# A change to a kernel

A Trainium2 kernel in raw Bass. Each change is traced through the code before it is run; then its result is given, and at the end why.

## The inputs

From the reference program:

~~~python
D_MODEL = 1024
BATCH = 1
SEQ = 128
DEPTH = 2
DEC_BATCH = 1
DEC_SEQ = 128
PAST_LEN = 128
GRID_W = 64
HEAD_DIM = 128
N_Q_HEADS = 8
N_KV_HEADS = 2
WINDOW = 128
BLOCK = 128
ROPE_BASE = 10000.0
DN_HEADS = 8
DN_DK = 128
DN_DV = 128
DN_CONV = 5
DN_CHUNK = 64
D_FF = 2816
N_EXPERTS = 8
TOP_K = 2
D_EXPERT = 3584
N_DENSE = (DEPTH + 1) // 2
N_MOE = DEPTH // 2
EPS = 1e-6
NEG_INF = -1e30
Q_W = N_Q_HEADS * HEAD_DIM
KV_W = N_KV_HEADS * HEAD_DIM
DN_KW = DN_HEADS * DN_DK
DN_VW = DN_HEADS * DN_DV
DN_QKV = 2 * DN_KW + DN_VW
SPLITS = (Q_W, KV_W, KV_W, DN_QKV, DN_VW, 2 * DN_HEADS, 2 * DN_HEADS, D_MODEL, D_MODEL)
IN_W = sum(SPLITS)
kernel_name = "hybrid_diffusion_swa_deltanet_prefix_ctx"
F32 = jnp.float32
_drawn_inputs = setup_inputs
def setup_inputs(seed: int = 0) -> dict:
    key = jax.random.key(seed)
    keys = jax.random.split(key, 64)
    counter = [0]
    def nxt():
        counter[0] += 1
        return keys[counter[0] - 1]
    def rnd(shape, scale):
        return jax.random.normal(nxt(), shape, F32) * scale
    d = {}
    d['x_prompt'] = rnd((BATCH, SEQ, D_MODEL), 1.0)
    d['x_sample'] = rnd((DEC_BATCH, DEC_SEQ, D_MODEL), 1.0)
    d['c'] = rnd((DEC_BATCH, D_MODEL), 1.0)
    for l in range(DEPTH):
        d['cache_k_l%d' % l] = rnd((DEC_BATCH, PAST_LEN, N_KV_HEADS, HEAD_DIM), 1.0)
        d['cache_v_l%d' % l] = rnd((DEC_BATCH, PAST_LEN, N_KV_HEADS, HEAD_DIM), 1.0)
        d['state_delta_l%d' % l] = rnd((DEC_BATCH, 2, DN_HEADS, DN_DK, DN_DV), 0.5)
    d['c_ctx'] = rnd((D_MODEL,), 1.0)
    d['w_ada'] = rnd((DEPTH, D_MODEL, 6 * D_MODEL), 0.5 * D_MODEL ** -0.5)
    d['b_ada'] = rnd((DEPTH, 6 * D_MODEL), 0.02)
    d['norm_g'] = 1.0 + rnd((DEPTH, 4, D_MODEL), 0.02)
    d['w_in'] = rnd((DEPTH, D_MODEL, IN_W), D_MODEL ** -0.5)
    d['attn_sink'] = rnd((DEPTH, N_Q_HEADS), 0.5)
    d['conv_w'] = rnd((DEPTH, DN_CONV, DN_QKV), DN_CONV ** -0.5)
    d['dn_a_log'] = jnp.log(jax.random.uniform(nxt(), (DEPTH, 2, DN_HEADS), F32, 1.0, 16.0))
    dt = jnp.exp(jax.random.uniform(nxt(), (DEPTH, 2, DN_HEADS), F32, float(np.log(1e-3)), float(np.log(1e-1))))
    d['dn_dt_bias'] = dt + jnp.log(-jnp.expm1(-dt))
    d['dn_norm_g'] = 1.0 + rnd((DEPTH, DN_DV), 0.02)
    d['w_pa'] = rnd((DEPTH, Q_W, D_MODEL), Q_W ** -0.5)
    d['w_pb'] = rnd((DEPTH, DN_VW, D_MODEL), DN_VW ** -0.5)
    d['w_o'] = rnd((DEPTH, D_MODEL, D_MODEL), D_MODEL ** -0.5)
    d['w_ff_gate'] = rnd((N_DENSE, D_MODEL, D_FF), D_MODEL ** -0.5)
    d['w_ff_up'] = rnd((N_DENSE, D_MODEL, D_FF), D_MODEL ** -0.5)
    d['w_ff_down'] = rnd((N_DENSE, D_FF, D_MODEL), D_FF ** -0.5)
    d['w_router'] = rnd((N_MOE, D_MODEL, N_EXPERTS), D_MODEL ** -0.5)
    d['w_e_gate'] = rnd((N_MOE, N_EXPERTS, D_MODEL, D_EXPERT), D_MODEL ** -0.5)
    d['w_e_up'] = rnd((N_MOE, N_EXPERTS, D_MODEL, D_EXPERT), D_MODEL ** -0.5)
    d['w_e_down'] = rnd((N_MOE, N_EXPERTS, D_EXPERT, D_MODEL), D_EXPERT ** -0.5)
    return d
def setup_inputs(seed=0):
    import zlib
    import numpy as np
    out = dict(_drawn_inputs(seed))
    spreads = {}
    factors = {}
    for name, (base, spread) in spreads.items():
        noise = np.random.default_rng([zlib.crc32(name.encode()), seed]).standard_normal(out[name].shape)
        drawn = base * np.exp(spread * noise) if base else spread * noise
        out[name] = __import__('jax').numpy.asarray(drawn.astype(out[name].dtype))
    for name, factor in factors.items():
        out[name] = (out[name] * factor).astype(out[name].dtype)
    return out
~~~

## The kernel

This version passes the check below. Parts that the changes do not touch are left out, as marked.

~~~python
from contextlib import ExitStack
import numpy as np
import concourse.bass as bass
from concourse import mybir
F32 = mybir.dt.float32
F32R = mybir.dt.float32r
I32 = mybir.dt.int32
ACT = mybir.ActivationFunctionType
ALU = mybir.AluOpType
AX_X = mybir.AxisListType.X
P = 128
G = 2
D = 1024
KC = D // P
# ... lines 15 to 20 left out
QKV_CH = 3 * DH
DFF = 2816
NEXP = 8
DEXP = 3584
# ... lines 25 to 31 left out
WRING = 3
LOOP = 12
LEVELS = 7
FF_STEPS = DFF // 256
FB = DEXP // 512
EXTRA = 3
# ... lines 38 to 43 left out
K_ROPE = K_ONE + P
K_IOTA = K_ROPE + 128
K_SEL = K_IOTA + 256
K_ALL = K_SEL + 2 * P
PAIRS = [0, 4, 1, 5, 2, 6, 3, 7, 8, 9, 10, 11]
def constants():
# ... lines 50 to 58 left out
    for n in range(LEVELS):
        s = 1 << n
        same = (r // (2 * s)) == (k // (2 * s))
        low = same & (r % (2 * s) >= s) & (k % (2 * s) < s)
# ... lines 63 to 76 left out
        self.sem, self.iters, self.off = sem, iters, {}
# ... lines 78 to 84 left out
    def at(self, name, l=0, i=0):
        return i * self.per + ((l * self.iters + 1) * self.per + self.off[name])
class Order:
    def __init__(self, steps):
        self.s, self.n = steps, 0
    def inc(self, ins, name):
        self.n += 1
        lo = 0
        for k, v in self.s.off.items():
            if lo < self.n <= v:
                assert k == name, (k, name)
            lo = v
        ins.then_inc(self.s.sem, 1)
        if self.n == self.s.per:
            self.n = 0
def program(nc, A):
    ctx = ExitStack()
    with ctx:
        def sb(name, shape, dt=F32):
            return ctx.enter_context(nc.sbuf_tensor(name, shape, dt))
        def sem(name):
            return ctx.enter_context(nc.semaphore(name))
        def steps(name, iters, names):
            return Steps(sem(name), iters, names)
        ring = sb("ring", [P, RING, UNIT])
        con = sb("con", [P, K_ALL])
# ... lines 111 to 118 left out
        ps = ctx.enter_context(nc.psum_tensor("ps", [P, 8, 512], F32))
        with nc.sbuf_tensor("bT", [P, 2, KC, G * P], F32R) as bT:
# ... lines 121 to 124 left out
        hT = turn_.enter_context(nc.sbuf_tensor("hT", [P, 2, KC, G * P], F32R))
        fT = turn_.enter_context(nc.sbuf_tensor("fT", [P, 2, 2, 4, P], F32R))
        turn_.close()
        dnx = sb("dnx", [P, WRING * 2 * UNIT + 2 * 2048 + 2048])
        def cut(t, at, shape):
            n = 1
            for k in shape:
                n *= k
            flat = t[:, at:at + n]
            names = "abcd"[:len(shape)]
            if len(shape) == 1:
                return flat
            return flat.rearrange("p (%s) -> p %s" % (" ".join(names), " ".join(names)),
                                  **{names[j]: shape[j] for j in range(len(shape))})
# ... lines 139 to 146 left out
        at = [0]
        def slot(shape):
# ... lines 149 to 155 left out
        ET = slot((2, G, P))
# ... lines 157 to 171 left out
        at[0] = 0
# ... lines 173 to 180 left out
        ngr = cut(qreg, 0, (2, D))
        sqj = cut(hreg, 0, (D,))
        tokf = tok[:, :, :].rearrange("p g c -> p (g c)")
        f_hs = [cut(tokf, 512 * s, (512,)) for s in range(2)]
# ... lines 185 to 191 stand in the diff
        def col(n):
            sm[0] += n
            assert sm[0] <= 1024
# ... lines 195 to 200 left out
        ga = [col(32).rearrange("p (g c) -> p g c", g=G) for _ in range(5)]
# ... lines 202 to 209 left out
        am = [[col(2) for _ in range(7)] for _ in range(2)]
        cwr = sb("cwr", [P, P])
        dng = sb("dng", [P, P])
# ... lines 213 to 219 stand in the diff
        rcol = [cut(tokf, 8192 + 2 * j, (G, 1)) for j in range(8)]
        ready = [sem("unit_ready%d" % j) for j in range(RING)]
        unit_used = sem("unit_used")
# ... lines 223 to 231 left out
        init_a = steps("init_act", 1, ["cond"])
        init_p = steps("init_pe", 1, ["condT"])
        init_v = steps("init_dve", 1, ["half", "condT"])
        lay_g = steps("layer_pool", 1, [("pads", 2)])
        cnd_a = steps("cond_act", 1, ["hi"])
        cnd_v = steps("cond_dve", 1, ["lo"])
        ada_v = steps("ada_dve", 1, [("row", 12), ("mod", 4)])
        rms_a = steps("rms_act", 4, [("ss", 2)])
        rms_v = steps("rms_dve", 4, ["ms"])
        rms_g = steps("rms_pool", 4, ["rstd"])
        nrm_p = steps("norm_pe", 2, ["bc0", "bc1", "t00", "t01", "t10", "t11"])
        nrm_v = steps("norm_dve", 2, ["a0", "h0", "a1", "h1", "l00", "l01", "l10", "l11"])
        nrm_a = steps("norm_act", 2, ["e00", "e01", "e10", "e11"])
        evac = steps("proj_evac", 1, ["b%d" % j for j in range(12)] + ["t%d" % j for j in range(9)])
        gat_p = steps("gates_pe", 1, ["ba", "cw", "gc"])
        gat_v = steps("gates_dve", 1, ["cw", "ba", "a", "na", "e1", "sp", "g0", "gcol", "gcs", "kd",
                                       "gc", "egc", "negc", "ekd", "b1", "rb", "beta"])
        gat_a = steps("gates_act", 1, ["eb", "ea", "el", "ln", ("ex", 2)])
        cnv_v = steps("conv_dve", QKV_CH // 2, ["t%d%d" % (j, s) for j in range(TAPS) for s in range(2)])
        cnv_a = steps("conv_act", QKV_CH // 2, ["s0", "s1"])
        nl_a = steps("gate_act", 1, ["sig"])
        nl_v = steps("gate_dve", 1, ["z"])
        l2_g = steps("l2_pool", 4, ["sq0", "sq1", "pw"])
        l2_p = steps("l2_pe", 4, ["ss", "bc0", "bc1"])
# ... lines 256 to 260 left out
        dn_p = steps("dn_pe", 4, both(["tr%d", "G%d", "gr%d", "m%d"])
# ... lines 262 to 266 left out
        dn_a = steps("dn_act", 4, both(["tok%d", "ET%d"]) + [x for v in lv for x in both(["E%d_%%d" % v])]
                     + both([("VN%d", 4), "Sf%d", ("sq%d", 2)]))
        rp_v = steps("rope_dve", 1, ["m0", "m1", "m2", "m3", "x1", "x2"])
        kt_p = steps("keys_pe", 1, ["k"])
        kt_a = steps("keys_act", 1, ["k", "o"])
        at_g = steps("attn_pool", 4, both(["q%d"]))
        at_p = steps("attn_pe", 4, both(["qt%d", "sc%d", "pt%d", "pv%d"]))
        at_v = steps("attn_dve", 4, both([("mx%d", 2), "mm%d", "nm%d", "sd%d", "dn%d", "rc%d", ("o%d", 2)]))
        at_a = steps("attn_act", 4, both(["qe%d", ("P%d", 2), "se%d", "pe%d"]))
        out_p = steps("out_pe", 1, ["tr%d" % j for j in range(8)] + ["mt%d" % j for j in range(4)])
        out_a = steps("out_act", 1, ["ev%d" % j for j in range(8)] + ["me%d" % j for j in range(4)])
        out_v = steps("out_dve", 1, ["lv%d" % j for j in range(8)] + [("ga", 4), ("gb", 4), ("m", 2)] + ["ml%d" % j for j in range(4)] + [("y", 2)])
        res_p = steps("resid_pe", 2, ["gb"])
        res_v = steps("resid_dve", 2, [("t", 2), ("x", 2)])
        ff_a = steps("ff_act", FF_STEPS, [("si", 2)])
        ff_h = steps("ff_hidden", FF_STEPS, ["he"])
        ff_v = steps("ff_dve", FF_STEPS, [("mu", 2)])
        ff_l = steps("ff_low", FF_STEPS, ["hl"])
        ff_p = steps("ff_pe", FF_STEPS, ["ht"])
        ffe_v = steps("ff_end", 1, [("y", 2)])
        rt_p = steps("router_pe", 1, ["lg", "pos"])
        rt_v = steps("router_dve", 1, ["lg", "m1", "e1", ("c1", 2), "f1", "l2", "m2", "e2", ("c2", 2), "f2",
                                       "mk", "d", "x1", "rc", "w2", "a1", "a2", "cmb", "pos", "acc",
# ... lines 290 to 305 stand in the diff
        u_proj = [u + U_ADA for u in u_ada]
        u_out = [u + U_PROJ for u in u_proj]
        u_ff = u_out[0] + U_OUT
        u_moe = u_out[1] + U_OUT
# ... lines 310 to 313 left out
        def wait_used(eng, u, i=0):
            eng.wait_ge(unit_used, i * LOOP + (u + 1 + WRING))
        def high(act, u, i=0):
            act.wait_ge(ready[u % RING], i * (16 * LOOP // RING) + (16 * (u // RING) + 16))
            wait_used(act, u - WRING, i)
            act.activation(part(u, 0), unit(u), ACT.Copy).then_inc(unit_hi, 1)
        def low(dve, u, i=0):
            dve.wait_ge(unit_hi, i * LOOP + (u + 1))
            dve.tensor_tensor(part(u, 1), unit(u), part(u, 0).bitcast(F32), ALU.subtract).then_inc(unit_lo, 1)
        def wait_hi(pe, u, i=0):
            pe.wait_ge(unit_hi, i * LOOP + (u + 1))
        def wait_lo(eng, u, i=0):
# ... lines 326 to 333 stand in the diff
            for x in range(EXTRA):
                with eng.If(n > x):
                    e = eng.value_load(over_tab[0:1, x:x + 1], min_val=0, max_val=NEXP - 1)
                    body(e, x)
# ... lines 338 to 342 left out
        def _(sp):
# ... lines 344 to 350 left out
            sp.sem_inc(unit_used, WRING)
            sp.sem_inc(unit_lo, RING)
            for l in range(DEPTH):
# ... lines 354 to 392 left out
                else:
                    def expert(e, u, i=0):
                        we = [A[n][0, bass.ds(e, 1)].rearrange("e (k p) n -> (e k) p n", p=P)
                              for n in ("w_e_gate", "w_e_up")]
                        wd = A["w_e_down"][0, bass.ds(e, 1)].rearrange("e (f k p) n -> (e f) p k n", p=P, k=2)
                        for f in range(FB + 1):
                            if f < FB:
                                for w in we:
                                    for h in range(2):
                                        rows(u, w, 4 * h, 512 * f, i)
                                        u += 1
                            if f > 0:
                                for h in range(2):
                                    load(u, wd[2 * (f - 1) + h], unit(u).rearrange("p (k n) -> p k n", k=2), i)
                                    u += 1
# ... lines 408 to 412 left out
        def _(pool):
# ... lines 414 to 429 left out
            for l in range(DEPTH):
# ... lines 431 to 461 left out
                with pool.Fori(0, 4) as i:
# ... lines 463 to 479 left out
                    for s in range(2):
                        pool.wait_ge(dn_v.sem, dn_v.at("AI%d" % s, l, i))
                        pool.wait_ge(s_lev, 16 * (l + 1))
                        pool.wait_ge(dn_p.sem, dn_p.at("V%d" % s, l, i - 1))
# ... lines 484 to 487 left out
                    for s in range(2):
                        pool.wait_ge(dn_v.sem, dn_v.at("ms%d" % s, l, i))
                        dg.inc(pool.tensor_tensor(ors[s], oss[s], mhalf[:, 0:2], ALU.pow), "rs%d" % s)
                        pool.wait_ge(dn_a.sem, dn_a.at("Sf%d" % s, l, i))
                        pool.dma_start(A["s_out%d" % l][0, :, bass.ds(i * 2 + s, 1)].rearrange("d h k v -> k (d h) v"),
                                       sfo[s]).then_inc(s_state[s], 16)
                with pool.Fori(0, 4) as i:
                    for s in range(2):
# ... lines 496 to 498 left out
                        pool.wait_ge(at_p.sem, at_p.at("qt%d" % s, l, i - 1))
                        ag.inc(pool.tensor_copy(qst[s], tok[:, :, bass.ds(i * P + 4 * P * s, P)]), "q%d" % s)
                pool.wait_ge(evac.sem, evac.at("t2", l))
# ... lines 502 to 511 left out
                pool.dma_start(A["y_out%d" % g][0], xt[:, g, :]).then_inc(s_out, 16)
            pool.wait_ge(s_out, 32 * DEPTH + 32)
        @block.scalar
# ... lines 515 to 521 stand in the diff
            def ss_(l, k, src, ready_):
                for g in range(G):
                    ready_(g)
                    if g or l or k:
                        act.wait_ge(rms_a.sem, rms_a.at("ss", l, k) - 2 + g)
                    orr.inc(AC(sqj, src(g), ACT.Square, accum_out=ss[:, g:g + 1]), "ss")
            def norm_(l, n):
                for g in range(G):
                    for h in range(2):
                        act.wait_ge(nrm_p.sem, nrm_p.at("t%d%d" % (g, h), l, n))
                        onr.inc(AC(hT[:, 0, 4 * h:4 * h + 4, g * P:(g + 1) * P],
                                   ps[:, 4 * g + h, :].rearrange("p (k t) -> p k t", k=4), ACT.Copy), "e%d%d" % (g, h))
            for l in range(DEPTH):
# ... lines 535 to 620 left out
                with act.Fori(0, 4) as i:
# ... lines 622 to 635 left out
                    for s in range(2):
                        act.wait_ge(at_p.sem, at_p.at("pt%d" % s, l, i))
                        act.wait_ge(at_p.sem, at_p.at("pv%d" % s, l, i - 1))
                        oat.inc(AC(prT[s], ps[:, 4 * s + 2, 0:384].rearrange("p (a b) -> p a b", a=3), ACT.Copy), "pe%d" % s)
                for j in range(8):
                    b, g, h = j // 4, j // 2 % 2, j % 2
                    act.wait_ge(out_p.sem, out_p.at("tr%d" % j, l))
# ... lines 643 to 646 left out
                for j in range(4):
                    g, h = j // 2, j % 2
                    act.wait_ge(out_p.sem, out_p.at("mt%d" % j, l))
# ... lines 650 to 656 left out
                if l == 0:
                    def silus(f, first=False):
                        if first:
                            wait_used(act, u_ff + 1)
                        else:
                            act.wait_ge(unit_used, f * 3 + (u_ff + 1 + WRING))
                        act.wait_ge(ff_v.sem, ff_v.at("mu", 0, f - 1))
                        for g in range(G):
                            off.inc(AC(f_hs[0][:, 256 * g:256 * g + 256], ps[:, g, 0:256], ACT.Silu), "si")
                    def hiddenT(f, s):
                        act.wait_ge(ff_p.sem, ff_p.at("ht", 0, f))
                        ofh.inc(AC(fT[:, s, 0].rearrange("p a b -> p (a b)"), ps[:, 2 + s, :], ACT.Copy), "he")
                    high(act, u_ff)
                    high(act, u_ff + 1)
# ... lines 671 to 728 stand in the diff
            pe.wait_ge(init_a.sem, init_a.at("cond"))
            for k in range(KC):
                ins = tr(ps[:, 0, 2 * k:2 * k + 2], condS[:, k * P:(k + 1) * P], 2)
            oi.inc(ins, "condT")
            pe.wait_ge(init_v.sem, init_v.at("condT"))
            def used(ins):
                ins.then_inc(unit_used, 1)
            def prod(u, i, outs, wide=512):
                wait_hi(pe, u, i)
                for x in range(2):
                    for o, hi, lo, c, first, _ in outs:
                        mm(o, (hi, lo)[x], part(u, 0)[:, c:c + wide], start=(first and x == 0), stop=False)
                wait_lo(pe, u, i)
                for o, hi, lo, c, _, last in outs:
                    ins = mm(o, hi, part(u, 1)[:, c:c + wide], start=False, stop=last)
                used(ins)
# ... lines 745 to 761 left out
            for l in range(DEPTH):
# ... lines 763 to 988 left out
                def gate_rows(n):
                    for g in range(G):
                        ins = bcast(2 * g, (2, 5)[n], g)
                    ore.inc(ins, "gb")
                gate_rows(0)
# ... lines 994 to 1024 stand in the diff
                        for k in range(KC):
                            for x in range(2):
                                ins = mm(ps[:, 0, NEXP * g:NEXP * (g + 1)], hT[:, x, k, g * P:(g + 1) * P].bitcast(F32), wr[:, k, :],
                                         start=(k + x == 0), stop=(k == KC - 1 and x == 1))
                    ort.inc(ins, "lg")
                    pe.wait_ge(rt_v.sem, rt_v.at("mk"))
                    before = con[:, K_STR:K_STR + P]
                    mk = rt[6]
                    mm(ps[:, 1, 0:8], before, mk[:, 0], start=True, stop=True)
                    mm(ps[:, 1, 8:16], before, mk[:, 1], start=True, stop=False)
                    mm(ps[:, 1, 8:16], ones, mk[:, 0], start=False, stop=True)
# ... lines 1036 to 1090 stand in the diff
            oi.inc(dve.memset(mhalf, -0.5), "half")
            dve.wait_ge(init_p.sem, init_p.at("condT"))
            oi.inc(CP(condT, ps[:, 0, 0:16].rearrange("p (k c) -> p k c", c=2)), "condT")
            def ms_(l, k):
                dve.wait_ge(rms_a.sem, rms_a.at("ss", l, k))
# ... lines 1096 to 1101 left out
            def norm_(l, n):
                ms_(l, 2 * n)
                dve.wait_ge(rms_g.sem, rms_g.at("rstd", l, 2 * n))
                for g in range(G):
                    dve.wait_ge(nrm_p.sem, nrm_p.at("bc%d" % g, l, n))
# ... lines 1107 to 1111 left out
                for g in range(G):
                    for h in range(2):
                        dve.wait_ge(nrm_a.sem, nrm_a.at("e%d%d" % (g, h), l, n))
                        onr.inc(rest(hT, h, g, 4 * g + h), "l%d%d" % (g, h))
            def resid(l, n):
                ms_(l, 2 * n + 1)
                dve.wait_ge(rms_g.sem, rms_g.at("rstd", l, 2 * n + 1))
                dve.wait_ge(res_p.sem, res_p.at("gb", l, n))
# ... lines 1120 to 1125 left out
            for l in range(DEPTH):
# ... lines 1127 to 1376 left out
                for j in range(4):
                    dve.wait_ge(out_a.sem, out_a.at("me%d" % j, l))
# ... lines 1379 to 1386 left out
                if l == 0:
                    def hidden(s, f, first=False):
                        dve.wait_ge(ff_a.sem, ff_a.at("si", 0, f))
                        for g in range(G):
                            off.inc(TT(f_hid[s][:, 256 * g:256 * g + 256], f_hs[0][:, 256 * g:256 * g + 256], ps[:, g, 256:512], ALU.mult), "mu")
                    dve.wait_ge(s_out, 32 * (l + 1))
                    def hl(f, s):
                        dve.wait_ge(ff_h.sem, ff_h.at("he", 0, f))
                        ofl.inc(TT(fT[:, s, 1].rearrange("p a b -> p (a b)"), ps[:, 2 + s, :],
                                   fT[:, s, 0].rearrange("p a b -> p (a b)").bitcast(F32), ALU.subtract), "hl")
                    low(dve, u_ff)
                    low(dve, u_ff + 1)
# ... lines 1399 to 1416 stand in the diff
                    wait_used(dve, u_ff + U_FF - 1)
                    for g in range(G):
                        ofe.inc(CP(y_sb[:, g, :], ps[:, 4 + 2 * g:6 + 2 * g, :].rearrange("p b c -> p (b c)")), "y")
                else:
                    lg, e1, c1, f1, l2, e2, mk, f2, c2, a1, a2, cmb = rt
                    m1, m2, dd, ex, x1_, rc, w2, _ = rcol
                    pos = cut(tokf, 8220, (24,))
                    dve.wait_ge(rt_p.sem, rt_p.at("lg"))
# ... lines 1425 to 1444 left out
                    dve.wait_ge(rt_a.sem, rt_a.at("ex"))
# ... lines 1446 to 1451 left out
                    dve.wait_ge(rt_p.sem, rt_p.at("pos"))
# ... lines 1453 to 1456 left out
                    seen = cut(tokf, 8280, (1,))
                    r(TS(ov, pos[:, 16:24], P + 0.5, None, ALU.is_gt), "ov")
                    r(dve.tensor_tensor_scan(cum, con[:, K_ONE:K_ONE + NEXP], ov, 0.0, ALU.mult, ALU.add), "cum")
                    r(TT(ovi, ov, con[:, K_IOTA:K_IOTA + NEXP], ALU.mult), "ovi")
                    for j in range(EXTRA):
                        r(STT(eq, cum, float(j + 1), ovi, ALU.is_equal, ALU.mult), "eq%d" % j)
# ... lines 1463 to 1516 stand in the diff
_W = ["w_ada", "b_ada", "norm_g", "w_in", "attn_sink", "conv_w", "dn_a_log", "dn_dt_bias", "dn_norm_g", "w_pa", "w_pb",
      "w_o", "w_ff_gate", "w_ff_up", "w_ff_down", "w_router", "w_e_gate", "w_e_up", "w_e_down", "x_prompt", "x_sample",
      "c", "c_ctx"]
_LAYER = {"cache_k%d": "cache_k_l%d", "cache_v%d": "cache_v_l%d", "state%d": "state_delta_l%d"}
def kernel(**inputs):
# ... lines 1522 to 1534 left out
    con, lev = constants()
# ... lines 1536 to 1550 left out
~~~

## The check

Each version is built for the chip and then run in the instruction-level simulator with its race detector on. The run must end, and the outputs must be finite and agree with the reference within bounds. A version can fail by a data race, a semaphore race, a deadlock, NaN or inf, wrong values, a read of memory that it has not written, or a refusal by the build. The simulator fills memory that was never written with NaN and refuses most reads of bytes that still belong to an earlier tile.

## Change 1, to the kernel above

~~~diff
--- before.py
+++ after.py
@@ -185,7 +185,7 @@
         f_hid = [cut(tokf, 1024 + 512 * s, (512,)) for s in range(2)]
         sel = cut(tokf, 4096, (G, P))
         selc = cut(tokf, 4352, (G, P))
-        selT = cut(tokf, 4608, (G, P))
+        selT = [cut(tokf, 2048 + 256 * s, (G, P)) for s in range(2)]
         ye = cut(tokf, 4864, (D,))
         f_acc = cut(tokf, 5888, (G, D))
         sm = [0]
@@ -213,7 +213,8 @@
         cond = hreg[0:2, 0:D]
         condS = hreg[0:2, D:2 * D]
         condR = [hT[:, x].rearrange("p a b -> p (a b)")[:, 0:KC * P].rearrange("p (k m) -> p k m", k=KC) for x in range(2)]
-        hTe = [hT[:, x].rearrange("p a b -> p (a b)")[:, 0:KC * P].rearrange("p (k m) -> p k m", k=KC) for x in range(2)]
+        hTe = [[hT[:, x].rearrange("p a b -> p (a b)")[:, s * D:(s + 1) * D].rearrange("p (k m) -> p k m", k=KC) for x in range(2)]
+               for s in range(2)]
         wr = sb("wr", [P, KC, NEXP])
         over_tab = sb("over_tab", [P, EXTRA + 1], I32)
         rt = [cut(tokf, 8000 + 16 * j, (G, NEXP)) for j in range(12)]
@@ -290,16 +291,19 @@
                                        "ov", "cum", "ovi"] + [x % j for j in range(EXTRA) for x in ("eq%d", "id%d")]
                      + ["n", "tab"])
         rt_a = steps("router_act", 1, ["ex"])
-        moe_v = steps("moe_dve", NEXP + EXTRA, [("sel", 2), ("selc", 2), "selT", "gl0", "gl1"]
-                      + ["mu0"] + [x for f in range(1, FB) for x in ("hl%d" % (f - 1), "mu%d" % f)] + ["hl%d" % (FB - 1)]
-                      + ["ye", ("add", 2), "done"])
-        moe_a = steps("moe_act", NEXP + EXTRA, ["ge0", "ge1", "si0"]
-                      + [x for f in range(1, FB) for x in ("he%d" % (f - 1), "si%d" % f)] + ["he%d" % (FB - 1)])
-        moe_p = steps("moe_pe", NEXP + EXTRA, ["sct", "ga0", "ga1"] + ["ht%d" % f for f in range(FB)] + ["sc0", "sc1"])
+        N = NEXP + EXTRA
+        moe_v = steps("moe_dve", N, ["mu0"] + [x for f in range(1, FB) for x in ("hl%d" % (f - 1), "mu%d" % f)] + ["hl%d" % (FB - 1)])
+        moe_a = steps("moe_act", N, ["si0"] + [x for f in range(1, FB) for x in ("he%d" % (f - 1), "si%d" % f)] + ["he%d" % (FB - 1)])
+        moe_p = steps("moe_pe", N, ["ht%d" % f for f in range(FB)])
+        pre_v = steps("fetch_dve", N, [("sel", 2), ("selc", 2), "selT", "gl0", "gl1"])
+        pre_a = steps("fetch_act", N, ["ge0", "ge1"])
+        pre_p = steps("fetch_pe", N, ["sct", "ga0", "ga1"])
+        post_v = steps("back_dve", N, ["ye", "add0", "add1", "done"])
+        post_p = steps("back_pe", N, ["sc0", "sc1"])
         V_STEPS = [init_v, cnd_v, ada_v, rms_v, nrm_v, gat_v, cnv_v, nl_v, l2_v, dn_v, rp_v, at_v, out_v, res_v,
-                   ff_v, ff_l, ffe_v, rt_v, moe_v]
-        A_STEPS = [init_a, cnd_a, rms_a, nrm_a, evac, gat_a, cnv_a, nl_a, dn_a, kt_a, at_a, out_a, ff_a, ff_h, rt_a, moe_a]
-        P_STEPS = [init_p, nrm_p, gat_p, l2_p, dn_p, kt_p, at_p, out_p, res_p, ff_p, rt_p, moe_p]
+                   ff_v, ff_l, ffe_v, rt_v, moe_v, pre_v, post_v]
+        A_STEPS = [init_a, cnd_a, rms_a, nrm_a, evac, gat_a, cnv_a, nl_a, dn_a, kt_a, at_a, out_a, ff_a, ff_h, rt_a, moe_a, pre_a]
+        P_STEPS = [init_p, nrm_p, gat_p, l2_p, dn_p, kt_p, at_p, out_p, res_p, ff_p, rt_p, moe_p, pre_p, post_p]
         G_STEPS = [lay_g, rms_g, l2_g, dn_g, at_g]
         U_ADA, U_PROJ, U_OUT, U_FF, U_EXP = 24, 30, 12, 3 * FF_STEPS, 6 * FB
         u_ada = [0, U_ADA + U_PROJ + U_OUT + U_FF]
@@ -326,8 +330,33 @@
             eng.wait_ge(unit_lo, i * LOOP + (u + 1 + RING))
         def mod_row(q, c, n):
             return mod[32 * q:32 * q + 2, c, 512 * n:512 * n + 512]
-        def gu_last(f):
-            return 6 * f + 1 if f else 3
+        def gu(f):
+            return 6 * f - 2 if f else 0
+        def experts(eng, fetch, body, back):
+            def at_(i, j, u, r, prev=True, next_=True):
+                def hook(f):
+                    if prev and f in (0, 1, 2, 3):
+                        back(i - 1 if isinstance(i, int) else i + (-1), 1 - j, f)
+                    if next_ and f in (2, 3, 4, 5):
+                        fetch(i + 1, i + 1, 1 - j, f)
+                body(i, j, u, r, hook)
+            for f in (2, 3, 4, 5):
+                fetch(0, 0, 0, f)
+            at_(0, 0, u_moe, 0, prev=False)
+            with eng.Fori(0, NEXP // 2 - 1) as i:
+                for j in (1, 2):
+                    at_(i * 2 + j, j % 2, u_moe + j * U_EXP, i * (2 * U_EXP // LOOP))
+            at_(NEXP - 1, 1, u_moe + (NEXP - 1) * U_EXP, 0, next_=False)
+            for f in (0, 1, 2, 3):
+                back(NEXP - 1, 1, f)
+            def second(e, x):
+                i = NEXP + x
+                for f in (2, 3, 4, 5):
+                    fetch(i, e, x % 2, f, 1)
+                body(i, x % 2, u_moe + i * U_EXP, 0, lambda f: None)
+                for f in (0, 1, 2, 3):
+                    back(i, x % 2, f)
+            second_blocks(eng, second)
         def second_blocks(eng, body):
             eng.wait_ge(rt_v.sem, rt_v.at("tab"))
             n = eng.value_load(over_tab[0:1, EXTRA:EXTRA + 1], min_val=0, max_val=EXTRA)
@@ -515,7 +544,7 @@
         def _(act):
             for s in A_STEPS:
                 act.sem_inc(s.sem, s.per)
-            (oi, ocd, orr, onr, oev, oga, ocv, onl, odn, okt, oat, oout, off, ofh, ort, omo) = (Order(s) for s in A_STEPS)
+            (oi, ocd, orr, onr, oev, oga, ocv, onl, odn, okt, oat, oout, off, ofh, ort, omo, opr) = (Order(s) for s in A_STEPS)
             AC = act.activation
             act.wait_ge(s_in, 16 * 6)
             oi.inc(AC(condS, cond, ACT.Silu), "cond")
@@ -671,58 +700,57 @@
                     high(act, u_ff + 2)
                     silus(0, True)
                     high(act, u_ff + 3)
+                    hiddenT(0, 0)
                     high(act, u_ff + 4)
-                    hiddenT(0, 0)
                     silus(1)
                     with act.Fori(0, (FF_STEPS - 3) // 4) as i:
                         for j in range(4):
                             for x in range(3):
+                                if x == 2:
+                                    hiddenT(i * 4 + (1 + j), (1 + j) % 2)
                                 high(act, u_ff + 5 + 3 * j + x, i)
-                            hiddenT(i * 4 + (1 + j), (1 + j) % 2)
                             silus(i * 4 + (2 + j))
                     for x in range(3):
+                        if x == 2:
+                            hiddenT(FF_STEPS - 2, 1)
                         high(act, u_ff + 29 + x)
-                    hiddenT(FF_STEPS - 2, 1)
                     silus(FF_STEPS - 1)
                     high(act, u_ff + 32)
                     hiddenT(FF_STEPS - 1, 0)
                 else:
                     act.wait_ge(rt_v.sem, rt_v.at("d"))
                     ort.inc(AC(rcol[3], rcol[2], ACT.Exp), "ex")
-                    def expert(i, u, r=0):
-                        high(act, u, r)
-                        high(act, u + 1, r)
-                        for h in range(2):
-                            act.wait_ge(moe_p.sem, moe_p.at("ga%d" % h, 0, i))
-                            omo.inc(AC(hTe[0][:, 4 * h:4 * h + 4], ps[:, 6 + h, :].rearrange("p (k t) -> p k t", k=4), ACT.Copy),
+                    def fetch(i, e, slot, f, block_=0):
+                        h = f - 4
+                        if h >= 0:
+                            act.wait_ge(pre_p.sem, pre_p.at("ga%d" % h, 0, i))
+                            opr.inc(AC(hTe[slot][0][:, 4 * h:4 * h + 4], ps[:, 6 + h, :].rearrange("p (k t) -> p k t", k=4), ACT.Copy),
                                     "ge%d" % h)
-                        n = 2
+                    def body(i, slot, u, r, hook):
                         for f in range(FB + 1):
-                            last = gu_last(f) if f < FB else U_EXP - 3
-                            while n <= last + (1 if f else 0):
-                                high(act, u + n, r)
-                                n += 1
+                            n = u + gu(f)
+                            if f < FB:
+                                for x in range(4):
+                                    high(act, n + x, r)
+                                n += 4
                             if f:
                                 act.wait_ge(moe_p.sem, moe_p.at("ht%d" % (f - 1), 0, i))
                                 omo.inc(AC(fT[:, (f - 1) % 2, 0].rearrange("p a b -> p (a b)"), ps[:, 2 + (f - 1) % 2, :], ACT.Copy),
                                         "he%d" % (f - 1))
-                                high(act, u + n, r)
-                                n += 1
+                                high(act, n, r)
+                                high(act, n + 1, r)
                             if f < FB:
-                                wait_used(act, u + gu_last(f), r)
+                                wait_used(act, u + gu(f) + 3, r)
                                 act.wait_ge(moe_v.sem, moe_v.at("mu%d" % (f - 1), 0, i) if f else moe_v.at("mu%d" % (FB - 1), 0, i - 1))
                                 omo.inc(AC(f_hs[0], ps[:, 0, :], ACT.Silu), "si%d" % f)
-                        assert n == U_EXP
-                    with act.Fori(0, NEXP // 2) as i:
-                        for j in range(2):
-                            expert(i * 2 + j, u_moe + j * U_EXP, i * (2 * U_EXP // LOOP))
-                    second_blocks(act, lambda e, x: expert(NEXP + x, u_moe + (NEXP + x) * U_EXP))
+                                hook(f)
+                    experts(act, fetch, body, lambda i, slot, f: None)
                 ss_(l, 3, lambda g: y_sb[:, g, :], lambda g: act.wait_ge(ffe_v.sem, ffe_v.at("y", l) - 1 + g))
         @block.tensor
         def _(pe):
             for s in P_STEPS:
                 pe.sem_inc(s.sem, s.per)
-            (oi, onr, oga, ol2, odn, okt, oat, oout, ore, off, ort, omo) = (Order(s) for s in P_STEPS)
+            (oi, onr, oga, ol2, odn, okt, oat, oout, ore, off, ort, omo, opr, opo) = (Order(s) for s in P_STEPS)
             mm = pe.matmul
             def tr(out, src, n=P):
                 return pe.transpose(out, src, con[0:n, K_ID:K_ID + n])
@@ -994,31 +1022,35 @@
                 pe.wait_ge(res_v.sem, res_v.at("x", l, 0))
                 norm_(l, 1)
                 if l == 0:
-                    def gate_up(u, i, f):
+                    def gate_up(u, i, f, s=None):
                         pe.wait_ge(ff_v.sem, ff_v.at("mu", 0, f - 1))
                         for x in range(2):
+                            if x and s is not None:
+                                hidden(f - 1, s)
                             prod(u + x, i, [(ps[:, g, 256 * x:256 * x + 256], hT[:, 0, k, g * P:(g + 1) * P],
                                              hT[:, 1, k, g * P:(g + 1) * P], k * 256, k == 0, k == KC - 1)
                                             for k in range(KC) for g in range(G)], 256)
-                    def down(u, i, f, s, at_=None):
+                    def hidden(f, s):
                         pe.wait_ge(ff_v.sem, ff_v.at("mu", 0, f))
                         for k in range(4):
                             ins = tr(ps[:, 2 + s, k * P:(k + 1) * P], f_hid[s][:, k * P:(k + 1) * P])
                         off.inc(ins, "ht")
+                    def down(u, i, f, s, at_=None):
                         pe.wait_ge(ff_l.sem, ff_l.at("hl", 0, f))
                         prod(u, i, [(ps[:, 4 + 2 * g + n, :], fT[:, s, 0, 2 * g + k], fT[:, s, 1, 2 * g + k],
                                      k * 1024 + n * 512, at_ == 0 and k == 0, at_ == 1 and k == 1)
                                     for k in range(2) for g in range(G) for n in range(2)])
                     gate_up(u_ff, 0, 0)
-                    gate_up(u_ff + 2, 0, 1)
+                    gate_up(u_ff + 2, 0, 1, 0)
                     down(u_ff + 4, 0, 0, 0, 0)
                     with pe.Fori(0, (FF_STEPS - 3) // 4) as i:
                         for j in range(4):
-                            gate_up(u_ff + 5 + 3 * j, i, i * 4 + (2 + j))
+                            gate_up(u_ff + 5 + 3 * j, i, i * 4 + (2 + j), (1 + j) % 2)
                             down(u_ff + 7 + 3 * j, i, i * 4 + (1 + j), (1 + j) % 2)
                     w = u_ff + 3 * FF_STEPS - 4
-                    gate_up(w, 0, FF_STEPS - 1)
+                    gate_up(w, 0, FF_STEPS - 1, 1)
                     down(w + 2, 0, FF_STEPS - 2, 1)
+                    hidden(FF_STEPS - 1, 0)
                     down(w + 3, 0, FF_STEPS - 1, 0, 1)
                 else:
                     for g in range(G):
@@ -1036,55 +1068,65 @@
                     mm(ps[:, 1, 16:24], ones, mk[:, 0], start=True, stop=False)
                     ort.inc(mm(ps[:, 1, 16:24], ones, mk[:, 1], start=False, stop=True), "pos")
                     pe.wait_ge(rt_v.sem, rt_v.at("pos"))
-                    def expert(i, u, r=0):
-                        pe.wait_ge(moe_v.sem, moe_v.at("selc", 0, i))
-                        pe.wait_ge(moe_v.sem, moe_v.at("add", 0, i - 1))
-                        for g in range(G):
-                            ins = tr(ps[:, 2, g * P:(g + 1) * P], selc[:, g])
-                        omo.inc(ins, "sct")
-                        for h in range(2):
+                    def fetch(i, e, slot, f, block_=0):
+                        if f == 3:
+                            pe.wait_ge(pre_v.sem, pre_v.at("selc", 0, i))
+                            for g in range(G):
+                                ins = tr(ps[:, 7, g * P:(g + 1) * P], selc[:, g])
+                            opr.inc(ins, "sct")
+                        h = f - 4
+                        if h >= 0:
+                            pe.wait_ge(pre_v.sem, pre_v.at("selT", 0, i))
                             for k in range(4):
                                 for g in range(G):
                                     ins = mm(ps[:, 6 + h, k * P:(k + 1) * P], h_tok[:, g, (4 * h + k) * P:(4 * h + k + 1) * P],
                                              sel[:, g], start=(g == 0), stop=(g == 1))
-                            omo.inc(ins, "ga%d" % h)
-                        pe.wait_ge(moe_v.sem, moe_v.at("gl1", 0, i))
+                            opr.inc(ins, "ga%d" % h)
+                    def back(i, slot, f):
+                        g = f - 1
+                        if f == 3:
+                            pe.wait_ge(post_v.sem, post_v.at("add1", 0, i))
+                        elif g >= 0:
+                            pe.wait_ge(post_v.sem, post_v.at(("ye", "add0")[g], 0, i))
+                            for n in range(2):
+                                ins = mm(ps[:, 6 + n, :], selT[slot][:, g], ye[:, n * 512:(n + 1) * 512], start=True, stop=True)
+                            opo.inc(ins, "sc%d" % g)
+                    def body(i, slot, u, r, hook):
+                        pe.wait_ge(pre_v.sem, pre_v.at("gl1", 0, i))
                         for f in range(FB + 1):
+                            n = u + gu(f)
                             if f < FB:
                                 pe.wait_ge(moe_v.sem, moe_v.at("mu%d" % (f - 1), 0, i) if f else moe_v.at("mu%d" % (FB - 1), 0, i - 1))
-                                for x in range(2):
-                                    for h in range(2):
-                                        prod(u, r, [(ps[:, x, :], hTe[0][:, 4 * h + k], hTe[1][:, 4 * h + k], k * 512,
-                                                     h + k == 0, h == 1 and k == 3) for k in range(4)])
-                                        u += 1
-                            if f > 0:
-                                b = (f - 1) % 2
-                                pe.wait_ge(moe_v.sem, moe_v.at("mu%d" % (f - 1), 0, i))
-                                for k in range(4):
-                                    ins = tr(ps[:, 2 + b, k * P:(k + 1) * P], f_hid[b][:, k * P:(k + 1) * P])
-                                omo.inc(ins, "ht%d" % (f - 1))
+                            for x in range(2):
+                                if x and f:
+                                    b = (f - 1) % 2
+                                    pe.wait_ge(moe_v.sem, moe_v.at("mu%d" % (f - 1), 0, i))
+                                    for k in range(4):
+                                        ins = tr(ps[:, 2 + b, k * P:(k + 1) * P], f_hid[b][:, k * P:(k + 1) * P])
+                                    omo.inc(ins, "ht%d" % (f - 1))
+                                if x and f < FB:
+                                    hook(f)
+                                for h in range(2 if f < FB else 0):
+                                    prod(n, r, [(ps[:, x, :], hTe[slot][0][:, 4 * h + k], hTe[slot][1][:, 4 * h + k], k * 512,
+                                                 h + k == 0, h == 1 and k == 3) for k in range(4)])
+                                    n += 1
+                            if f:
                                 pe.wait_ge(moe_v.sem, moe_v.at("hl%d" % (f - 1), 0, i))
                                 for h in range(2):
-                                    prod(u, r, [(ps[:, 4 + n, :], fT[:, b, 0, 2 * h + k], fT[:, b, 1, 2 * h + k],
-                                                 k * 1024 + n * 512, f == 1 and h + k == 0, f == FB and h + k == 2)
-                                                for k in range(2) for n in range(2)])
-                                    u += 1
-                        pe.wait_ge(moe_v.sem, moe_v.at("ye", 0, i))
-                        for g in range(G):
-                            for n in range(2):
-                                ins = mm(ps[:, (6, 2)[g] + n, :], selT[:, g], ye[:, n * 512:(n + 1) * 512], start=True, stop=True)
-                            omo.inc(ins, "sc%d" % g)
-                    with pe.Fori(0, NEXP // 2) as i:
-                        for j in range(2):
-                            expert(i * 2 + j, u_moe + j * U_EXP, i * (2 * U_EXP // LOOP))
-                    second_blocks(pe, lambda e, x: expert(NEXP + x, u_moe + (NEXP + x) * U_EXP))
+                                    if f == 1 and h == 0:
+                                        pe.wait_ge(post_v.sem, post_v.at("ye", 0, i - 1))
+                                    prod(n, r, [(ps[:, 4 + n_, :], fT[:, b, 0, 2 * h + k], fT[:, b, 1, 2 * h + k],
+                                                 k * 1024 + n_ * 512, f == 1 and h + k == 0, f == FB and h + k == 2)
+                                                for k in range(2) for n_ in range(2)])
+                                    n += 1
+                    experts(pe, fetch, body, back)
                 pe.wait_ge(ffe_v.sem, ffe_v.at("y", l))
                 gate_rows(1)
         @block.vector
         def _(dve):
             for s in V_STEPS:
                 dve.sem_inc(s.sem, s.per)
-            (oi, ocd, oad, orm, onr, oga, ocv, onl, ol2, odn, orp, oat, oout, ore, off, ofl, ofe, ort, omo) = (Order(s) for s in V_STEPS)
+            (oi, ocd, oad, orm, onr, oga, ocv, onl, ol2, odn, orp, oat, oout, ore, off, ofl, ofe, ort, omo, opr, opo) = (Order(s) for s in V_STEPS)
             TT, TS, STT, CP = dve.tensor_tensor, dve.tensor_scalar, dve.scalar_tensor_tensor, dve.tensor_copy
             def own(st, name, l=0, i=0):
                 dve.wait_ge(st.sem, st.at(name, l, i))
@@ -1399,18 +1441,20 @@
                     low(dve, u_ff + 2)
                     hidden(0, 0)
                     low(dve, u_ff + 3)
+                    hl(0, 0)
                     low(dve, u_ff + 4)
-                    hl(0, 0)
                     hidden(1, 1)
                     with dve.Fori(0, (FF_STEPS - 3) // 4) as i:
                         for j in range(4):
                             for x in range(3):
+                                if x == 2:
+                                    hl(i * 4 + (1 + j), (1 + j) % 2)
                                 low(dve, u_ff + 5 + 3 * j + x, i)
-                            hl(i * 4 + (1 + j), (1 + j) % 2)
                             hidden(j % 2, i * 4 + (2 + j))
                     for x in range(3):
+                        if x == 2:
+                            hl(FF_STEPS - 2, 1)
                         low(dve, u_ff + 29 + x)
-                    hl(FF_STEPS - 2, 1)
                     hidden(0, FF_STEPS - 1)
                     low(dve, u_ff + 32)
                     hl(FF_STEPS - 1, 0)
@@ -1463,54 +1507,59 @@
                         r(dve.tensor_reduce(idf[:, j:j + 1], eq, AX_X, ALU.add), "id%d" % j)
                     r(CP(idf[:, EXTRA:EXTRA + 1], cum[:, NEXP - 1:NEXP]), "n")
                     r(CP(over_tab[:, :], idf), "tab")
-                    def expert(e, i, u, rr=0, block_=0):
-                        dve.wait_ge(moe_p.sem, moe_p.at("ga1", 0, i - 1))
-                        for g in range(G):
-                            omo.inc(TS(sel[:, g], con[:, K_IOTA + P * block_:K_IOTA + P * (block_ + 1)],
-                                       pos[:, bass.ds(e + NEXP * g, 1)], mk.rearrange("p g e -> p (g e)")[:, bass.ds(e + NEXP * g, 1)],
-                                       ALU.is_equal, ALU.mult), "sel")
-                        own(moe_v, "sel", 0, i)
-                        for g in range(G):
-                            omo.inc(TS(selc[:, g], sel[:, g], cmb.rearrange("p g e -> p (g e)")[:, bass.ds(e + NEXP * g, 1)], None,
-                                       ALU.mult), "selc")
-                        dve.wait_ge(moe_p.sem, moe_p.at("sct", 0, i))
-                        omo.inc(CP(selT.rearrange("p g t -> p (g t)"), ps[:, 2, 0:256]), "selT")
-                        low(dve, u, rr)
-                        for h in range(2):
-                            dve.wait_ge(moe_a.sem, moe_a.at("ge%d" % h, 0, i))
-                            omo.inc(TT(hTe[1][:, 4 * h:4 * h + 4], ps[:, 6 + h, :].rearrange("p (k t) -> p k t", k=4),
-                                       hTe[0][:, 4 * h:4 * h + 4].bitcast(F32), ALU.subtract), "gl%d" % h)
-                        n = 1
+                    def fetch(i, e, slot, f, block_=0):
+                        if f == 2:
+                            dve.wait_ge(pre_p.sem, pre_p.at("ga1", 0, i + (-1)))
+                            for g in range(G):
+                                opr.inc(TS(sel[:, g], con[:, K_IOTA + P * block_:K_IOTA + P * (block_ + 1)],
+                                           pos[:, bass.ds(e + NEXP * g, 1)], mk.rearrange("p g e -> p (g e)")[:, bass.ds(e + NEXP * g, 1)],
+                                           ALU.is_equal, ALU.mult), "sel")
+                            own(pre_v, "sel", 0, i)
+                            for g in range(G):
+                                opr.inc(TS(selc[:, g], sel[:, g], cmb.rearrange("p g e -> p (g e)")[:, bass.ds(e + NEXP * g, 1)], None,
+                                           ALU.mult), "selc")
+                        elif f == 3:
+                            dve.wait_ge(pre_p.sem, pre_p.at("sct", 0, i))
+                            opr.inc(CP(selT[slot].rearrange("p g t -> p (g t)"), ps[:, 7, 0:256]), "selT")
+                        else:
+                            h = f - 4
+                            dve.wait_ge(pre_a.sem, pre_a.at("ge%d" % h, 0, i))
+                            opr.inc(TT(hTe[slot][1][:, 4 * h:4 * h + 4], ps[:, 6 + h, :].rearrange("p (k t) -> p k t", k=4),
+                                       hTe[slot][0][:, 4 * h:4 * h + 4].bitcast(F32), ALU.subtract), "gl%d" % h)
+                    def back(i, slot, f):
+                        if f == 0:
+                            dve.wait_ge(unit_used, i * U_EXP + (u_moe + U_EXP + WRING))
+                            dve.wait_ge(post_p.sem, post_p.at("sc1", 0, i + (-1)))
+                            opo.inc(CP(ye, ps[:, 4:6, :].rearrange("p b c -> p (b c)")), "ye")
+                        elif f < 3:
+                            g = f - 1
+                            dve.wait_ge(post_p.sem, post_p.at("sc%d" % g, 0, i))
+                            own(post_v, "add%d" % g, 0, i + (-1))
+                            opo.inc(TT(f_acc[:, g], f_acc[:, g], ps[:, 6:8, :].rearrange("p b c -> p (b c)"), ALU.add), "add%d" % g)
+                            if g:
+                                own(post_v, "add1", 0, i)
+                                opo.inc(dve.memset(seen, 1.0), "done")
+                    def body(i, slot, u, r, hook):
                         for f in range(FB + 1):
-                            last = gu_last(f) if f < FB else U_EXP - 3
-                            while n <= last + (1 if f else 0):
-                                low(dve, u + n, rr)
-                                n += 1
+                            n = u + gu(f)
+                            if f < FB:
+                                for x in range(4):
+                                    low(dve, n + x, r)
+                                    if f == 0 and x == 1:
+                                        hook(0)
+                                n += 4
                             if f:
                                 dve.wait_ge(moe_a.sem, moe_a.at("he%d" % (f - 1), 0, i))
                                 omo.inc(TT(fT[:, (f - 1) % 2, 1].rearrange("p a b -> p (a b)"), ps[:, 2 + (f - 1) % 2, :],
                                            fT[:, (f - 1) % 2, 0].rearrange("p a b -> p (a b)").bitcast(F32), ALU.subtract), "hl%d" % (f - 1))
-                                low(dve, u + n, rr)
-                                n += 1
+                                low(dve, n, r)
+                                low(dve, n + 1, r)
                             if f < FB:
                                 dve.wait_ge(moe_a.sem, moe_a.at("si%d" % f, 0, i))
                                 omo.inc(TT(f_hid[f % 2], f_hs[0], ps[:, 1, :], ALU.mult), "mu%d" % f)
-                        assert n == U_EXP
-                        wait_used(dve, u + U_EXP - 1, rr)
-                        omo.inc(CP(ye, ps[:, 4:6, :].rearrange("p b c -> p (b c)")), "ye")
-                        for g in range(G):
-                            dve.wait_ge(moe_p.sem, moe_p.at("sc%d" % g, 0, i))
-                            omo.inc(TT(f_acc[:, g], f_acc[:, g], ps[:, (6, 2)[g]:(6, 2)[g] + 2, :].rearrange("p b c -> p (b c)"), ALU.add), "add")
-                        own(moe_v, "add", 0, i)
-                        omo.inc(dve.memset(seen, 1.0), "done")
-                    with dve.Fori(0, NEXP // 2) as i:
-                        for j in range(2):
-                            own(moe_v, "done", 0, i * 2 + (j - 1))
-                            expert(i * 2 + j, i * 2 + j, u_moe + j * U_EXP, i * (2 * U_EXP // LOOP))
-                    own(moe_v, "done", 0, NEXP - 1)
-                    def second(e, x):
-                        expert(e, NEXP + x, u_moe + (NEXP + x) * U_EXP, 0, 1)
-                    second_blocks(dve, second)
+                                if f:
+                                    hook(f)
+                    experts(dve, fetch, body, back)
                     for g in range(G):
                         ofe.inc(CP(y_sb[:, g, :], f_acc[:, g]), "y")
                 resid(l, 1)
~~~

### Trace

1. Hunks in order.
   - `selT`: one (G,P) cut at tokf 4608 becomes two, at 2048 and 2304.
   - `hTe`: two slots of 1024 floats in each half of hT.
   - Step tables: `moe_*` shrink; `pre_*` and `post_*` are new, five semaphores in all.
   - `gu_last` becomes `gu`; `experts` is the new driver for three engines.
   - ACT: the dense layer's `hiddenT` moves one `high` earlier; experts split into `fetch` and `body`.
   - PE: dense transposes go between gate and up; experts use `fetch`, `back`, `body`. sct moves to bank 7, sc1 to banks 6 and 7.
   - DVE: matching changes for `hl`, `ye`, `add`, `seen`.

2. Do unit numbers still match the SP load order? SP loads 4 units for f=0, then per f four gate/up and two down, and at f=7 two down. `gu`: 0, 4, 10, ..., 40 at f=7. Down units are gu+4 and gu+5 (8, 9 for f=1), and 40, 41 at f=7, so U_EXP = 42 is filled. Expert sequence: 0, then i=0..2 with j=1,2 giving 1..6, then 7. For i=1, j=1: expert 3, u = u_moe+42, r = 7, and 7*12 = 84 added, which makes u_moe+126 = 3*42. Numbers agree.

3. Do `Order` counts hold? pre_v: sel x2, selc x2, selT, gl0, gl1 in f=2,3,4,5, 7 in all. post_v: ye at f=0, add0 at 1, add1 and done at 2. post_p: sc0 at f=1, sc1 at f=2. moe_v: mu0, then hl0, mu1, ..., hl6. moe_p: ht0 to ht6. Unpacking lists gain opr, opo on DVE and PE, opr on ACT, in list order. The build assertion is met.

4. Dense layer deadlock? PE: units 0,1; unit 2; ht(0); unit 3; unit 4. ACT: hi 0,1,2, si0, hi 3 (needs used 0), he(0), hi 4 (needs used 1), si1 (needs used 3). DVE: lo 2, mu0, lo 3, hl(0), lo 4, mu1. Unit 3 needs hi 3, before he(0), and lo 3, before hl(0), and ht(0) needs only mu0. Middle, j=0: ACT hi 5, hi 6 (used 3), he(1), hi 7 (used 4), si2 (used 6); PE 5, ht(1), 6, 7; DVE lo 5, lo 6, hl(1), lo 7. Last: units 29, ht(9), 30, 31, then `hidden(FF_STEPS - 1, 0)`, 32; ACT's hi 32 needs used 29. Parity: f-1 = 4i+1+j gives (1+j)%2, the buffer `hidden` on DVE filled. Everything advances.

5. Dense reuse: bank 2+s is rewritten by ht(f) after down(f-2), which waited for hl(f-2); fT[s] is rewritten by he(f) after ht(f), behind the same down. PE matmuls finish in program order, as the Trainium skill's TensorE page states, so ht(f) implies that down read its fT. Ordered.

6. Expert engine cycle, f between 1 and 6. PE: gate n, n+1; ht(f-1); hook; up n+2, n+3; wait hl(f-1); down n+4, n+5. ACT: hi n..n+3 (n+3 needs used n), he(f-1), hi n+4 (used n+1), hi n+5 (used n+2), wait used n+3, si(f). DVE: lo n..n+3, hl(f-1), lo n+4, n+5, mu(f), hook. Used n+2 requires PE past its hook, so each PE hook must need only earlier DVE work.
   - f=1: `("ye", "add0")[g]` waits ye(i-1); DVE made it at f=0 after lo of the second unit.
   - f=2: waits add0(i-1), issued by DVE after mu1.
   - f=3: waits add1(i-1) and selc(i+1), issued after mu2.
   - f=4, 5: waits selT(i+1), issued after mu3 from the sct of PE's f=3.
   DVE's sides wait sc0 at f=1, sc1 at f=2, sct at f=3: PE issues each before that f's up, hence before mu(f). ge0 and ge1 follow si4 and si5 on ACT and need only ga. No cycle.

7. Could DVE's ye wait stall the tail? It asks `i * U_EXP + (u_moe + U_EXP + WRING)`; for i=0 that is u_moe+42+3, the count after unit 41 of expert 0. PE reaches that with lo 40, 41 issued in the previous body. ACT's hi of the next expert's unit 2 needs used 41, also reached. For expert 7 the value is u_moe+336+3, exact. It closes.

8. PSUM banks 6 and 7: sc0 -> add0 reads -> sc1 (waits add0) -> add1 -> sct in bank 7 (waits add1) -> selT copy -> ga0 in 6, ga1 in 7 (both after selT) -> ge -> gl -> next sc0, behind `gl1` waited at body start. In these two banks a bank collision would need two engines; each pair is separated. Banks 4 and 5: down with f==1, h==0 waits ye(i-1) before overwriting. For expert 0 the value is off["ye"], already met by the initial `sem_inc`.

9. hTe slots: fetch(i+1) writes slot 1-j, last read by body(i-1). ACT waits ga0(i+1), issued by PE after all of body(i-1); PE order closes it. Slot 1 is floats 1024..2047 of each hT half, in bounds (2048). The router's hT reads precede ga0(0) on PE, so that region is free. Slots for extra blocks: i=8 slot 0, i=9 slot 1, consistent.

10. selT slots: the write in fetch(i+1) f=3 follows sct(i+1), which follows sc1(i-1), the last reader of that slot. Is tokf 2048..2560 free? Printed cuts from tokf cover 0..2047, 4096..4607, 4864..7935 and 8000 upward; nothing printed lies there. The place of `h_tok` is in a left-out line; the `tokf` definition and the printed cuts directly after it name no such cut. It rests on the printed lines as free.

11. DVE's own hazards. sel(i+1) waits ga1(i), after which sel and selc have no readers. f_acc: `own(post_v, "add%d" % g, 0, i + (-1))` orders the read-modify-write. `seen`: own add1(i) counts past done(i-1), so the repeated memset is ordered. ye rewrite waits sc1(i-2) for expert i-1. The final y copy follows the own of add1, so f_acc has settled, also after the extra blocks.

12. f_hid and fT across experts: mu0 writes f_hid[0], last read by ht6 of the preceding expert, issued at f=7 before the new products. fT[0] gets he0 after ht0, behind the last down. f_hs[0] waits mu6(i-1). Ordered.

13. Legality: new operands are the same instruction kinds as before; expressions such as `i + 1` inside `bass.ds` and `at` extend forms already used. No SBUF growth.

14. Weighing: no fault met. The riskiest new access is sc1 into banks 6 and 7, shared with fetch; `add0` and `add1` waits and `gl1` close it. Remaining doubt is the unseen occupant of tokf 2048. A pass is expected.

Verdict before the run: it passes the check (chance of passing: 83 in 100).

### Result

The version passed the check.

## Why change 1 passed

A near version deadlocked:

~~~text
DeadlockException: Deadlock detected!
simulate(): machine quiescent with 7 timeline(s) still parked — deadlock:
  Core 0: DVE waits for ACT, ACT waits for PE, PE waits for DVE.
  The program has branches, so an instruction said to be still to come may never run.
  Core 0: DVE is stuck at I-18288 (TensorTensor, kernel.py:326): unit_high (Sem105) is 222 and must be >= 223. ACT I-3727 (Activation, kernel.py:323) adds 1 on each pass of its loop, and ACT is stuck in that loop at I-3838; 251 more instructions would add to it.
[cut]
~~~

From that version to this one:

~~~diff
--- before.py
+++ after.py
@@ -336,5 +336,5 @@
             def at_(i, j, u, r, prev=True, next_=True):
                 def hook(f):
-                    if prev and f in (0, 1, 2):
+                    if prev and f in (0, 1, 2, 3):
                         back(i - 1 if isinstance(i, int) else i + (-1), 1 - j, f)
                     if next_ and f in (2, 3, 4, 5):
@@ -348,5 +348,5 @@
                     at_(i * 2 + j, j % 2, u_moe + j * U_EXP, i * (2 * U_EXP // LOOP))
             at_(NEXP - 1, 1, u_moe + (NEXP - 1) * U_EXP, 0, next_=False)
-            for f in (0, 1, 2):
+            for f in (0, 1, 2, 3):
                 back(NEXP - 1, 1, f)
             def second(e, x):
@@ -355,5 +355,5 @@
                     fetch(i, e, x % 2, f, 1)
                 body(i, x % 2, u_moe + i * U_EXP, 0, lambda f: None)
-                for f in (0, 1, 2):
+                for f in (0, 1, 2, 3):
                     back(i, x % 2, f)
             second_blocks(eng, second)
@@ -1085,11 +1085,11 @@
                     def back(i, slot, f):
                         g = f - 1
-                        if g >= 0:
+                        if f == 3:
+                            pe.wait_ge(post_v.sem, post_v.at("add1", 0, i))
+                        elif g >= 0:
                             pe.wait_ge(post_v.sem, post_v.at(("ye", "add0")[g], 0, i))
                             for n in range(2):
                                 ins = mm(ps[:, 6 + n, :], selT[slot][:, g], ye[:, n * 512:(n + 1) * 512], start=True, stop=True)
                             opo.inc(ins, "sc%d" % g)
-                            if g == 1:
-                                pe.wait_ge(post_v.sem, post_v.at("add1", 0, i))
                     def body(i, slot, u, r, hook):
                         pe.wait_ge(pre_v.sem, pre_v.at("gl1", 0, i))
@@ -1532,5 +1532,5 @@
                             dve.wait_ge(post_p.sem, post_p.at("sc1", 0, i + (-1)))
                             opo.inc(CP(ye, ps[:, 4:6, :].rearrange("p b c -> p (b c)")), "ye")
-                        else:
+                        elif f < 3:
                             g = f - 1
                             dve.wait_ge(post_p.sem, post_p.at("sc%d" % g, 0, i))
~~~

The riskiest place is PE's wait for `add1` of the previous expert, which guards the reuse of bank 7 before `sct`. PE runs `hook(f)` before the up products of step f. From f=1 on, DVE runs `hook(f)` only after `mu%d` of step f, which needs those up products. So from f=1 on, of the work that DVE issues in its hooks, a PE hook may only wait for that of an earlier hook.

The near version broke this. Inside `if g == 1`, at f=2, PE issued `sc1` and at once waited for `add1`. DVE issues `add1` in its own hook(2), after mu2.

The message fits exactly. `u_moe` is 165. DVE needs `unit_high` 223, so it is at unit 222, which is unit 57 of the experts, or unit 15 of expert 1. At f=2 `gu` is 10, so this is the second down unit, n+5. Its `high` needs the use of n+2, the first up unit, which PE never reached. That is the printed ring: DVE on ACT, ACT on PE, PE on DVE. The printed part of the message does not show PE's exact wait. By the code it is `add1`, the only DVE increment that PE needs before n+2 and that DVE, stopped at n+5, has not issued.

This version moves the wait to `if f == 3:`, and the hook now includes 3. DVE finishes `add1` after mu2, which needs nothing from f=3. `back` still precedes `fetch`, so `sct` stays behind the wait. The rule comes from the code's engine order.

The trace in hindsight. Step 6 decided it. It listed each engine's order, stated that PE's hook may need only earlier DVE work, and placed the `add1` wait at f=3 after mu2. Step 8 gave what that wait protects in bank 7. Step 10 rested on left-out lines: the place of `h_tok` is not printed, so 2048 to 2559 of `tokf` was taken as free from the printed cuts. The pass settles that doubt for the simulator, as it shows no conflict there. The chip itself was not run.

To carry over. When work of one loop step is hooked into another across engines, check for each wait in a hook that the awaited increment is issued before anything that depends on what the waiting engine issues after that hook.
